# A change to a kernel

A Trainium2 kernel in raw Bass. Each change is traced through the code before it is run; then its result is given, and at the end why.

## The inputs

From the reference program:

~~~python
D_MODEL = 1024
BATCH = 1
SEQ = 1024
DEPTH = 1
DEC_BATCH = 8
DEC_SEQ = 16
PAST_LEN = 256
CHUNK = 64
N_MEM = 256
D_MIX = D_MODEL
D_RWKV = D_MIX // 2
RWKV_HEAD = 64
RWKV_HEADS = D_RWKV // RWKV_HEAD
W_LORA = 64
A_LORA = 64
G_LORA = 128
C_RWKV = 3 * D_RWKV + W_LORA + A_LORA + G_LORA
D_DIFF = D_MIX - D_RWKV
DIFF_HEADS = 4
DIFF_V = D_DIFF // DIFF_HEADS
DIFF_QK = DIFF_V // 2
C_DIFF_QK = DIFF_HEADS * 2 * DIFF_QK
C_DIFF = 2 * C_DIFF_QK + D_DIFF
C_IN = C_RWKV + C_DIFF
MEM_HEADS = 4
MEM_HEAD = D_MODEL // MEM_HEADS
N_GROUPS = 4
EXPERTS_PER_GROUP = 8
N_EXPERTS = N_GROUPS * EXPERTS_PER_GROUP
TOP_K = 2
D_EXPERT = D_MODEL // 2
MOE_BLOCK = 128
Q_BLOCK = 128
DEEPNORM_ALPHA = (2.0 * DEPTH) ** 0.25
DEEPNORM_BETA = (8.0 * DEPTH) ** -0.25
LN_EPS = 1e-5
RMS_EPS = 1e-5
RWKV_GN_EPS = 64e-5
NEG_INF = -1e30
kernel_name = 'hybrid_rwkv7_diffattn_hmoe_stream'
~~~

The reference program's inputs, by name, type and shape:

~~~text
x_prompt: float32 [1, 1024, 1024]
x_sample: float32 [8, 16, 1024]
mem_prompt: float32 [1, 256, 1024]
cache_diff_k: float32 [1, 8, 4, 256, 128]
cache_diff_v: float32 [1, 8, 4, 256, 128]
cache_mem_k: float32 [1, 8, 256, 1024]
cache_mem_v: float32 [1, 8, 256, 1024]
state_rwkv: float32 [1, 8, 8, 64, 64]
state_shift: float32 [1, 8, 1, 1792]
w_in: float32 [1, 1024, 3328]
rwkv_mu: float32 [1, 1792]
rwkv_w0: float32 [1, 512]
rwkv_w2: float32 [1, 64, 512]
rwkv_a0: float32 [1, 512]
rwkv_a2: float32 [1, 64, 512]
rwkv_g2: float32 [1, 128, 512]
rwkv_k_k: float32 [1, 512]
rwkv_k_a: float32 [1, 512]
rwkv_r_k: float32 [1, 8, 64]
rwkv_ln_w: float32 [1, 512]
rwkv_ln_b: float32 [1, 512]
diff_lq1: float32 [1, 64]
diff_lk1: float32 [1, 64]
diff_lq2: float32 [1, 64]
diff_lk2: float32 [1, 64]
diff_subln: float32 [1, 128]
w_out: float32 [1, 1024, 1024]
ln1_g: float32 [1, 1024]
ln1_b: float32 [1, 1024]
mem_wq: float32 [1, 1024, 1024]
mem_wk: float32 [1, 1024, 1024]
mem_wv: float32 [1, 1024, 1024]
mem_wo: float32 [1, 1024, 1024]
ln2_g: float32 [1, 1024]
ln2_b: float32 [1, 1024]
moe_w_group: float32 [1, 1024, 4]
moe_b_group: float32 [1, 4]
moe_w_expert: float32 [1, 1024, 32]
moe_b_expert: float32 [1, 32]
moe_w1: float32 [1, 32, 1024, 512]
moe_w3: float32 [1, 32, 1024, 512]
moe_w2: float32 [1, 32, 512, 1024]
ln3_g: float32 [1, 1024]
ln3_b: float32 [1, 1024]
~~~

## The kernel

This version passes the check below. Parts that the changes do not touch are left out, as marked.

~~~python
from contextlib import ExitStack
import concourse.bass as bass
from concourse import mybir
F32 = mybir.dt.float32
I32 = mybir.dt.int32
U32 = mybir.dt.uint32
ALU = mybir.AluOpType
ACT = mybir.ActivationFunctionType
AX = mybir.AxisListType
ds = bass.ds
P = 128
D = 1024
KT = D // P
SEQ = 1024
PT = SEQ // P
DB, DS = 8, 16
T = SEQ + DB * DS
NT = T // P
CHUNK = 64
# ... lines 20 to 24 left out
PAST = 256
N_MEM = 256
NEG = -1e30
LAM_INIT = 0.2
# ... lines 29 to 35 stand in the diff
            return c.enter_context(nc.sbuf_tensor(name, shape, dt))
        sems = []
        def sem(name):
            sems.append(c.enter_context(nc.semaphore(name)))
            return sems[-1]
        wh = sb("w_head", [P, KT, 3, P])
        qT = sb("qT", [P, T + DS])
        kT = sb("kT", [P, T])
# ... lines 44 to 47 left out
        S = sb("scores", [P, 2, 2, SEQ])
        at = sb("attn", [P, 2, SEQ])
# ... lines 50 to 65 left out
        iota_done, tables = sem("iota_done"), sem("tables_done")
        pj_full, pj_evac = sem("transposed_ready"), sem("transposed_copied")
        s_ready, s_biased, s_exp = sem("scores_ready"), sem("scores_biased"), sem("scores_exp")
        at_ready, pv_done, o_saved = sem("attn_ready"), sem("pv_done"), sem("o_saved")
# ... lines 70 to 76 stand in the diff
        JOBS = NPROJ + sum(groups) + 3
        first_job = [NPROJ + sum(groups[:u]) for u in range(10)]
        CH = T // 3
        block = c.enter_context(nc.Block())
        @block.sync
        def _(sp):
            sp.nop().then_inc(kv_out, 16)
            sp.dma_start(sub[:], io["subln"]).then_inc(consts_in, 16)
            for n, name in enumerate(("diff_lq1", "diff_lk1", "diff_lq2", "diff_lk2")):
                sp.dma_start(lqk[:, n, :], io[name].broadcast_to([P, QK])).then_inc(consts_in, 16)
            with sp.Fori(0, HEADS) as h:
                sp.wait_ge(proj_done, 1 + h)
# ... lines 89 to 98 left out
                sp.dma_start(io["out_diff_k_prompt"][ds(h, 1), :, :].rearrange("o (t p) d -> p (o t) d", p=P),
                             ktok[:, 0:PT, :]).then_inc(kv_out, 16)
                sp.dma_start(io["out_diff_v_prompt"][ds(h, 1), :, :].rearrange("o (t p) d -> p (o t) d", p=P),
                             v[:, 0:PT, :]).then_inc(kv_out, 16)
                sp.dma_start(io["out_diff_k_sample"][ds(h, 1), :, :].rearrange("o p d -> p (o d)"),
                             ktok[:, PT, :]).then_inc(kv_out, 16)
                sp.dma_start(io["out_diff_v_sample"][ds(h, 1), :, :].rearrange("o p d -> p (o d)"),
                             v[:, PT, :]).then_inc(kv_out, 16)
            sp.wait_ge(kv_out, 16 + 64 * HEADS)
        @block.gpsimd
        def _(pool):
            nc.gpsimd.iota(itmp[:, :], pattern=[[-1, SEQ]], base=SEQ - P, channel_multiplier=1).then_inc(iota_done, 1)
            pool.wait_ge(tables, 1)
            for r in range(4):
                q = slice(32 * r, 32 * r + 32)
# ... lines 114 to 119 stand in the diff
            def then(ins):
                chained[0] += 1
                ins.then_inc(dvec, 1)
                dve.wait_ge(dvec, chained[0])
            dve.nop().then_inc(s_biased, 1)
            slope = 8.0 * 2.0 ** -2
            dve.wait_ge(iota_done, 1)
            then(nc.vector.tensor_copy(tabP[:], itmp[:]))
            then(nc.vector.scalar_tensor_tensor(S[:, 0, 0, :], tabP[:], -1.0, tabP[:], ALU.mult, ALU.max))
            ins = nc.vector.tensor_scalar(tabP[:], S[:, 0, 0, :], -slope, None, ALU.mult)
            then(ins)
            nc.vector.memset(tabP[0:CHUNK, SEQ - CHUNK:SEQ], NEG).then_inc(tables, 1)
            dve.wait_ge(iota_done, 5)
            then(nc.vector.tensor_copy(S[:, 0, 0, 0:PAST + DS], itmp[:, 0:PAST + DS]))
            then(nc.vector.scalar_tensor_tensor(S[:, 1, 0, 0:PAST + DS], S[:, 0, 0, 0:PAST + DS], -1.0,
                                                S[:, 0, 0, 0:PAST + DS], ALU.mult, ALU.max))
            then(nc.vector.memset(tabS[:], NEG))
            for g in range(2):
                nc.vector.tensor_scalar(tabS[:, g, 0:PAST], S[:, 1, 0, 0:PAST], -slope, None, ALU.mult)
                for r in range(4):
                    q = slice(32 * r, 32 * r + 32)
                    o = PAST + DS * (4 * g + r)
                    ins = nc.vector.tensor_scalar(tabS[q, g, o:o + DS], S[q, 1, 0, PAST:PAST + DS], -slope, None,
                                                  ALU.mult)
            then(ins)
            then(nc.vector.memset(qT[:, T:T + DS], 0.0))
            dve.wait_ge(consts_in, 80)
            for n in range(2):
                then(nc.vector.tensor_tensor_reduce(sq[:, 0:QK], lqk[:, 2 * n, :], lqk[:, 2 * n + 1, :], 1.0, 0.0,
                                                    ALU.mult, ALU.add, lam[:, n:n + 1]))
            then(nc.vector.tensor_scalar(sub[:], sub[:], 1.0 - LAM_INIT, None, ALU.mult))
            dve.nop().then_inc(tables, 1)
            dve.wait_ge(actc, 1)
            then(nc.vector.tensor_tensor(lam[:, 4:5], lam[:, 3:4], lam[:, 2:3], ALU.subtract))
            then(nc.vector.tensor_scalar(lam[:, 5:6], lam[:, 4:5], -LAM_INIT, None, ALU.add))
            SETUP = chained[0]
            CHAIN = 10 * 2 + 10 * 4 + 3
            with dve.Fori(0, HEADS) as h:
                at_link = [0]
                def link(ins):
                    at_link[0] += 1
                    ins.then_inc(dvec, 1)
                    dve.wait_ge(dvec, CHAIN * h + SETUP + at_link[0])
                def bias_and_max(u):
# ... lines 164 to 167 left out
                    st = stat[:, u % 2, :]
# ... lines 169 to 174 left out
                def combine(u):
                    dve.wait_ge(s_exp, 20 * h + 2 * u + 2)
                    w = width[u]
                    st = stat[:, u % 2, :]
# ... lines 179 to 204 left out
        def _(act):
# ... lines 206 to 208 left out
            with act.Fori(0, HEADS) as h:
# ... lines 210 to 215 left out
                act.wait_ge(kv_out, 16 + 64 * h)
# ... lines 217 to 225 left out
                def exponentials(u):
                    act.wait_ge(s_biased, 1 + 10 * h + u + 1)
                    w, st = width[u], stat[:, u % 2, :]
                    for k in range(2):
                        nc.scalar.activation(S[:, u % 2, k, 0:w], S[:, u % 2, k, 0:w], ACT.Exp, bias=st[:, 2 + k:3 + k],
                                             scale=0.125, accum_out=st[:, 4 + k:5 + k]).then_inc(s_exp, 1)
# ... lines 232 to 252 left out
        def _(pe):
            pe.nop().then_inc(proj_done, 1)
            pe.nop().then_inc(pv_done, 1)
            pe.wait_ge(tables, 2)
            with pe.Fori(0, HEADS) as h:
# ... lines 258 to 279 left out
                for q in range(3):
                    o = bank()
                    for t in range(4 * q, min(4 * q + 4, NT)):
                        mm = nc.tensor.transpose(o[:, (t % 4) * P:(t % 4) * P + P], kT[:, P * t:P * t + P], ident[:])
                        if t == 0:
                            mm.then_inc(proj_done, 1)
# ... lines 286 to 342 left out
    return sems
RH = 8
NB = C_RWKV // P
XW = 1 + SEQ + DB * (DS + 1)
TW = DB * (DS + 1)
DECAY = 0.6065306597126334
def rwkv_projection(nc, xT, pool_dmas, pa_d, io):
    with ExitStack() as c:
        def sb(name, shape, dt=F32):
            return c.enter_context(nc.sbuf_tensor(name, shape, dt))
        sems = []
        def sem(name):
            sems.append(c.enter_context(nc.semaphore(name)))
            return sems[-1]
# ... lines 357 to 364 left out
        block = c.enter_context(nc.Block())
        GROUPS = [(0, HALF), (HALF, HALF), (SEQ, P)]
        @block.sync
        def _(sp):
            sp.nop().then_inc(row_out, 16)
            sp.wait_ge(zero, 1)
            with sp.Fori(0, NB // 2) as i:
                for b in range(2):
                    sp.wait_ge(row_ready, 1 + 2 * i + b + 1)
                    sp.dma_start(pa_d[:, ds(2 * i + b, 1), :].rearrange("p o x -> p (o x)"),
                                   row[:, b, :]).then_inc(row_out, 16)
            sp.wait_ge(row_ready, 1 + NB)
            sp.dma_start(io["out_shift"], last[:]).then_inc(last_out, 16)
            sp.wait_ge(row_out, 16 + 16 * NB)
            sp.wait_ge(last_out, 16)
        @block.gpsimd
        def _(pool):
            nc.gpsimd.memset(row[:, :, 0:1], 0.0).then_inc(zero, 1)
            pool.dma_start(shift[:], io["shiftT"]).then_inc(s_in, 16)
            with pool.Fori(0, NB // 2) as i:
                for b in range(2):
                    pool.wait_ge(full, 1 + 6 * i)
                    pool.dma_start(w[:, b, :, :].rearrange("p k (o n) -> p k o n", o=1),
                                 io["w_in_rwkv"][:, :, ds(2 * i + b, 1), :]).then_inc(w_got[b], 16)
        @block.scalar
        def _(act):
            act.nop().then_inc(row_ready, 1)
            act.wait_ge(s_in, 16)
            with act.Fori(0, NB // 2) as i:
                for b in range(2):
                    act.wait_ge(row_out, 16 + 32 * i)
                    for q, (c0, n) in enumerate(GROUPS):
# ... lines 397 to 399 left out
                        else:
                            dst = row[:, b, 1 + SEQ:XW].rearrange("p (b i) -> p b i", i=DS + 1)
                            src = ps[:, 3 * b + q, 0:n].rearrange("p (b i) -> p b i", i=DS)
                            nc.scalar.copy(dst[:, :, 1:DS + 1], src).then_inc(copied, 1)
                            nc.scalar.copy(last[:, ds(2 * i + b, 1), 1:DB + 1].rearrange("p o b -> p (o b)"),
                                           src[:, :, DS - 1])
# ... lines 406 to 410 left out
        def _(pe):
            pe.nop().then_inc(full, 1)
            with pe.Fori(0, NB // 2) as i:
                for b in range(2):
                    pe.wait_ge(w_got[b], 16 * i + 16)
                    for q, (c0, n) in enumerate(GROUPS):
                        pe.wait_ge(row_ready, 1 + 2 * i)
                        for k in range(KT):
                            mm = nc.tensor.matmul(ps[:, 3 * b + q, 0:n], w[:, b, k, :], xT[:, k, c0:c0 + n],
# ... lines 420 to 426 stand in the diff
        sems = []
        def sem(name):
            sems.append(c.enter_context(nc.semaphore(name)))
            return sems[-1]
        vecs = sb("rwkv_vectors", [P, 6, 4])
        mu = sb("mu", [P, NB])
        w2 = sb("w2_a2", [P, D_RWKV])
# ... lines 434 to 447 stand in the diff
        dec = sb("decay", [P, HALF])
        rate = sb("rate", [P, HALF])
        kk = sb("kk", [P, HALF])
# ... lines 451 to 469 left out
        St = sb("state", [P, 2, 4, 64])
# ... lines 471 to 479 left out
        cin, masks, x_got = sem("rwkv_consts_in"), sem("masks_made"), sem("pa_tile_in")
# ... lines 481 to 494 left out
        o_mm, o_copied = of_group("o_ready"), of_group("o_copied")
        gate, o_fin, o_tr, o_mix = sem("gate_ready"), sem("o_final"), sem("o_turned"), sem("o_in_mix")
        st_out, exq, ab_mm, exv = sem("states_stored"), sem("q_expanded"), sem("ab_ready"), sem("values_expanded")
# ... lines 498 to 504 stand in the diff
            return ap.rearrange("p (g t) -> p g t", g=4)
        def flat(ap):
            return ap.rearrange("p a b -> p (a b)")
# ... lines 508 to 515 left out
        def each_tile(eng, front, solve, tail):
            front(0, 0, 0)
            solve(0, 0, 0)
            with eng.Fori(0, (PT - 2) // 2) as i:
# ... lines 520 to 525 left out
        def _(sp):
            for n, name in enumerate(("w0", "a0", "k_k", "k_a", "r_k")):
                sp.dma_start(vecs[:, n, :], io[name]).then_inc(cin, 16)
            sp.dma_start(mu[:], io["mu"]).then_inc(cin, 16)
            sp.dma_start(w2[0:64, :], io["w2"]).then_inc(cin, 16)
            sp.dma_start(w2[64:P, :], io["a2"]).then_inc(cin, 16)
            sp.dma_start(g2[:], io["g2"]).then_inc(cin, 16)
            sp.dma_start(lnw[:], io["rwkv_ln_w"].broadcast_to([P, D_RWKV])).then_inc(cin, 16)
            sp.dma_start(lnb[:], io["rwkv_ln_b"].broadcast_to([P, D_RWKV])).then_inc(cin, 16)
            sp.dma_start(Ss[:], io["state"]).then_inc(cin, 16)
            with sp.Fori(0, PT) as t:
                sp.wait_ge(x_used, 1 + t)
                sp.dma_start(x[:, :, 0:P + 1], pa_d[:, :, ds(P * t, P + 1)]).then_inc(x_got, 16)
            sp.wait_ge(x_used, 1 + PT)
            sp.dma_start(x[:, :, :], pa_d[:, :, 1 + SEQ:XW]).then_inc(x_got, 16)
            for g in range(2):
                sp.wait_ge(st_new[g], 2 * PT)
            sp.dma_start(io["out_state_prompt"], St[:, 0, :, :]).then_inc(st_out, 16)
            for g in range(2):
                sp.wait_ge(st_new[g], 2 * PT + 2)
            sp.dma_start(io["out_state_sample"], So[:]).then_inc(st_out, 16)
# ... lines 547 to 595 stand in the diff
                        if l == 0:
                            pool.wait_ge(gram_used[g], 4 * t + 4)
                        elif l == 2:
                            pool.wait_ge(x0[g], t + 1)
                        elif l > 2:
                            pool.wait_ge(nx[g], 5 * t + l - 2)
                        nc.gpsimd.tensor_tensor(N[:, g, l % 2, :, :], G[:, g, :, 0, :],
                                                lmask[:, l:l + 1, :].broadcast_to([P, 4, P]),
# ... lines 604 to 607 left out
        def _(dve):
            def chain(signal, before):
                at = [0]
                def link(ins):
                    at[0] += 1
                    ins.then_inc(signal, 1)
                    dve.wait_ge(signal, before + at[0])
                return link
            def shift(t, sample):
                link = chain(fch, 1 + FCH * t)
                if sample:
                    xv = x[:].rearrange("p c (b i) -> p c b i", i=DS + 1)
                    cur, prev = xv[:, :, :, 1:DS + 1], xv[:, :, :, 0:DS]
                    shv = sh[:].rearrange("p c (b i) -> p c b i", i=DS)
# ... lines 622 to 625 left out
                if sample:
                    for n in range(NB):
                        ins = nc.vector.tensor_tensor(shv[:, n], prev[:, n], cur[:, n], ALU.subtract)
                else:
                    ins = nc.vector.tensor_tensor(shv, prev, cur, ALU.subtract)
                link(ins)
                link(nc.vector.tensor_tensor(sh[:], sh[:], bc(mu[:], P), ALU.mult))
                if sample:
                    for n in range(NB):
                        ins = nc.vector.tensor_tensor(shv[:, n], shv[:, n], cur[:, n], ALU.add)
                else:
                    ins = nc.vector.tensor_tensor(shv, shv, cur, ALU.add)
# ... lines 638 to 649 left out
            def channel_values(t, u, sample):
                link = chain(fch, 1 + FCH * t + 6)
                r, k = sh[:, 0:4, :], sh[:, 4:8, :]
                size = DS if sample else CHUNK
# ... lines 654 to 706 left out
            def solve(t, u, sample):
# ... lines 708 to 729 left out
                for g in range(2):
                    dve.wait_ge(qab[g], t + 1)
                    ins = nc.vector.tensor_tensor(QT[:, 2 * g:2 * g + 2, :],
                                                  ps[:, 4 * g + 2, 0:2 * P].rearrange("p (g t) -> p g t", g=2),
                                                  kr[:, u, 2 * g:2 * g + 2, 1, :], ALU.add)
                    if not sample:
                        Wc = g4(W[:, u, :])[:, 2 * g:2 * g + 2, :].rearrange("p g (c i) -> p g c i", i=CHUNK)
                        Wc = Wc[:, :, :, CHUNK - 1:CHUNK]
                        for cc in range(2):
# ... lines 739 to 741 left out
                            ins = nc.vector.tensor_tensor(
# ... lines 743 to 746 left out
                if not sample:
                    for cc in range(2):
                        for g in range(2):
                            dve.wait_ge(st_mm[g], 2 * t + cc + 1)
                            for n in range(2):
# ... lines 752 to 754 left out
                                ins = nc.vector.scalar_tensor_tensor(
# ... lines 756 to 758 left out
                else:
                    link = chain(vch, VCH * t + 2)
                    for q in range(4):
# ... lines 762 to 765 left out
                        for hf in range(2):
# ... lines 767 to 770 left out
                            for z, src in enumerate((bt[:, u, h:h + 1, :], vt[:, u, h:h + 1, :], pg[:, h, 1:2, :])):
                                ins = nc.vector.tensor_tensor(ex[:, z, :, :], src.broadcast_to([P, DB, 64]), seq,
# ... lines 773 to 791 left out
            dve.wait_ge(cin, CONSTS)
            nc.vector.tensor_scalar(vecs[:, 5, :], vecs[:, 3, :], -1.0, 1.0, ALU.mult, ALU.add).then_inc(fch, 1)
            dve.wait_ge(fch, 1)
            dve.wait_ge(masks, MASKS)
            each_tile(dve, front, solve, tail)
        @block.scalar
        def _(act):
# ... lines 799 to 820 left out
            def output(t):
                act.wait_ge(o_tr, t + 1)
                nc.scalar.copy(mixT[:, 0:4, ds(P * t, P)], g4(ps[:, 3, :])).then_inc(o_mix, 1)
# ... lines 824 to 876 left out
            act.wait_ge(masks, MASKS)
# ... lines 878 to 882 left out
        def _(pe):
# ... lines 884 to 894 left out
            def norms(t):
                pe.wait_ge(kk_sq, t + 1)
                nc.tensor.matmul(ps[:, 3, :], pair1[:], t1[:], start=True, stop=True).then_inc(nrm, 1)
# ... lines 898 to 1070 left out
            pe.wait_ge(cin, CONSTS)
            pe.wait_ge(masks, MASKS)
            each_tile(pe, front, solve, tail)
    return sems
# ... lines 1075 to 1079 left out
MAX_BLOCKS = 2 * T // P + EXPERTS
# ... lines 1081 to 1084 left out
def mix_and_norm(nc, mixT, h1_d, io):
    with ExitStack() as c:
        def sb(name, shape, dt=F32):
            return c.enter_context(nc.sbuf_tensor(name, shape, dt))
        def sem(name):
            return c.enter_context(nc.semaphore(name))
# ... lines 1091 to 1095 left out
        st = sb("ln_stats", [P, 3, 16])
        bn = sb("bn_stats", [P, 2, 6])
        ps = c.enter_context(nc.psum_tensor("ps_mix", [P, 3, D], F32))
        cin, w_got = sem("ln1_in"), sem("w_out_in")
        x_got = [sem(f"x_tile_in_{u}") for u in range(3)]
        stored = [sem(f"h1_stored_{u}") for u in range(3)]
        staged, mm_done, ch, var, root = sem("mix_staged"), sem("mix_product"), sem("dve_chain3"), sem("ln1_var"), \
            sem("ln1_sqrt")
        normed, scaled, h_ready = sem("ln1_normed"), sem("ln1_scaled"), sem("h1_ready")
        aggr_begun = sem("ln1_aggregation_begun")
        block = c.enter_context(nc.Block())
        @block.sync
        def _(sp):
            for u in range(3):
                sp.nop().then_inc(stored[u], 16)
            sp.dma_start(w[:], io["w_out"]).then_inc(w_got, 16)
            sp.dma_start(g[:], io["ln1_g"].broadcast_to([P, D])).then_inc(cin, 16)
            sp.dma_start(b[:], io["ln1_b"].broadcast_to([P, D])).then_inc(cin, 16)
            with sp.Fori(0, 3) as i:
                for u in range(3):
                    sp.wait_ge(normed, 1 + 3 * i)
                    sp.dma_start(x[:, u, :], io["x"][ds(3 * P * i + P * u, P), :]).then_inc(x_got[u], 16)
                for u in range(3):
                    sp.wait_ge(h_ready, 3 * i + u + 1)
                    sp.dma_start(h1_d[ds(3 * P * i + P * u, P), :], r[:, u, :]).then_inc(stored[u], 16)
            for u in range(3):
                sp.wait_ge(stored[u], 64)
        @block.gpsimd
        def _(pool):
            pool.wait_ge(cin, 32)
            with pool.Fori(0, 3) as i:
                for u in range(3):
                    pool.wait_ge(mm_done, 1 + 3 * i)
                    nc.gpsimd.tensor_copy(ms[:, u, :, :], mixT[:, :, ds(3 * P * i + P * u, P)]).then_inc(staged, 1)
                for u in range(3):
                    pool.wait_ge(normed, 1 + 3 * i + u + 1)
                    nc.gpsimd.tensor_tensor(r[:, u, :], r[:, u, :], g[:], ALU.mult).then_inc(scaled, 1)
                    pool.wait_ge(scaled, 3 * i + u + 1)
                    nc.gpsimd.tensor_tensor(r[:, u, :], r[:, u, :], b[:], ALU.add).then_inc(h_ready, 1)
        @block.tensor
        def _(pe):
            pe.nop().then_inc(mm_done, 1)
            pe.wait_ge(w_got, 16)
            with pe.Fori(0, 3) as i:
                for u in range(3):
                    pe.wait_ge(staged, 3 * i + u + 1)
                    pe.wait_ge(normed, 1 + 3 * i)
                    for n in range(2):
                        for k in range(KT):
                            mm = nc.tensor.matmul(ps[:, u, HALF * n:HALF * n + HALF], ms[:, u, k, :],
                                                  w[:, k, HALF * n:HALF * n + HALF], start=k == 0, stop=k == KT - 1)
                    mm.then_inc(mm_done, 1)
        @block.scalar
        def _(act):
            with act.Fori(0, 3) as i:
                for u in range(3):
                    act.wait_ge(var, 3 * i + u + 1)
                    nc.scalar.activation(st[:, u, 3:4], st[:, u, 2:3], ACT.Sqrt).then_inc(root, 1)
        @block.vector
        def _(dve):
            dve.nop().then_inc(normed, 1)
            with dve.Fori(0, 3) as i:
                at = [0]
                def link(ins):
                    at[0] += 1
                    ins.then_inc(ch, 1)
                    dve.wait_ge(ch, 15 * i + at[0])
# ... lines 1163 to 1178 left out
def memory_and_router(nc, ident, L, h1_d, h2_d, io):
    with ExitStack() as c:
        def sb(name, shape, dt=F32):
            return c.enter_context(nc.sbuf_tensor(name, shape, dt))
        def sem(name):
            return c.enter_context(nc.semaphore(name))
# ... lines 1185 to 1192 left out
        S = sb("mem_probs", [P, 2 * D])
# ... lines 1194 to 1197 left out
        st = sb("mem_stats", [P, 4, 8])
# ... lines 1199 to 1203 left out
        kv_done, kv_copied, kv_out = sem("mem_product"), sem("mem_copied"), sem("mem_stored")
# ... lines 1205 to 1246 left out
            def _(act):
                for n in range(8):
                    m, h = n // 2 % 2, n % 2
                    act.wait_ge(kv_done, n + 1)
                    dst = (cv[:, 0, m, HALF * h:HALF * h + HALF], mv[:, m, HALF * h:HALF * h + HALF])[n // 4]
                    nc.scalar.copy(dst, pM[:, HALF * (n % 2):HALF * (n % 2) + HALF]).then_inc(kv_copied, 1)
                for n in range(4):
                    act.wait_ge(kv_done, 9 + n)
                    nc.scalar.copy(mkT[:, 2 * n:2 * n + 2, :].rearrange("p k t -> p (k t)"),
                                   pS[:, HALF * n:HALF * n + HALF]).then_inc(kv_copied, 1)
                act.wait_ge(kv_copied, 12)
# ... lines 1258 to 1262 left out
        y_mm, ch, var, root, h_out = sem("wo_product"), sem("dve_chain4"), sem("ln2_var"), sem("ln2_sqrt"), sem("h2_out")
        r_ready, lg_mm, lg_c, pad = sem("h2_ready"), sem("logits_ready"), sem("logits_copied"), sem("pads_zero")
        scaled, normed = sem("ln2_scaled"), sem("ln2_normed")
# ... lines 1266 to 1268 left out
        block = c.enter_context(nc.Block())
# ... lines 1270 to 1282 left out
        def _(sp):
# ... lines 1284 to 1308 left out
            sp.dma_start(h2_d[T:T + 1, :], zero[:]).then_inc(h_out, 16)
            sp.wait_ge(h_out, 16 * (NT + 1))
        @block.gpsimd
        def _(pool):
            nc.gpsimd.memset(qT[:, :, P:P + DS], 0.0).then_inc(pad, 1)
            nc.gpsimd.memset(zero[:], 0.0).then_inc(pad, 1)
            with pool.Fori(0, NT) as t:
                pool.wait_ge(normed, t + 1)
                nc.gpsimd.tensor_tensor(r[:], r[:], g[:], ALU.mult).then_inc(scaled, 1)
                pool.wait_ge(scaled, t + 1)
                nc.gpsimd.tensor_tensor(r[:], r[:], b[:], ALU.add).then_inc(r_ready, 1)
# ... lines 1320 to 1420 left out
        def _(act):
# ... lines 1422 to 1438 left out
            def attend(t, u, sample):
# ... lines 1440 to 1455 left out
                nc.scalar.activation(st[:, 3, 3:4], st[:, 3, 2:3], ACT.Sqrt).then_inc(root, 1)
            each_tile(act, front, attend, turned_h2)
        @block.vector
        def _(dve):
# ... lines 1460 to 1463 left out
            def attend(t, u, sample):
                at = [0]
                def link(ins):
                    at[0] += 1
                    ins.then_inc(ch, 1)
                    dve.wait_ge(ch, VCH * t + at[0])
# ... lines 1470 to 1500 left out
                nc.vector.tensor_scalar(r[:], r[:], st[:, 3, 0:1], st[:, 3, 4:5], ALU.subtract,
                                        ALU.mult).then_inc(normed, 1)
# ... lines 1503 to 1505 left out
def route(nc, L, rt, pool_dmas, io):
    with ExitStack() as c:
        def sb(name, shape, dt=F32):
            return c.enter_context(nc.sbuf_tensor(name, shape, dt))
        def sem(name):
            return c.enter_context(nc.semaphore(name))
# ... lines 1512 to 1517 left out
        both = sb("both_hot", [P, NT, EXPERTS])
# ... lines 1519 to 1527 left out
        fill = sb("empty_rows", [P, MAX_BLOCKS + 2, 3], I32)
        pr = c.enter_context(nc.psum_tensor("ps_rank", [P, HALF], F32))
        pc = c.enter_context(nc.psum_tensor("ps_count", [P, HALF], F32))
        b_in, io_done, ch, ex_in, ex = sem("router_bias_in"), sem("iotas"), sem("dve_chain5"), sem("exp_args"), sem("exps")
# ... lines 1532 to 1534 left out
        block = c.enter_context(nc.Block())
        W = MAX_BLOCKS + 2
        @block.sync
        def _(sp):
            sp.dma_start(bias[:, 0:4], io["b_group"].broadcast_to([P, 4])).then_inc(b_in, 16)
            sp.dma_start(bias[:, 4:LOGITS], io["b_expert"].broadcast_to([P, EXPERTS])).then_inc(b_in, 16)
            sp.wait_ge(fills, 3)
            sp.dma_start(io["slots"].rearrange("(b p) z -> p b z", p=P), fill[:]).then_inc(filled, 16)
            sp.wait_ge(filled, 16)
        @block.gpsimd
        def _(pool):
            nc.gpsimd.iota(ioi[:], pattern=[[1, W]], base=0, channel_multiplier=0).then_inc(io_done, 1)
            nc.gpsimd.iota(tok[:], pattern=[[P, NT]], base=0, channel_multiplier=1).then_inc(io_done, 1)
# ... lines 1548 to 1550 left out
            nc.gpsimd.affine_select(out=upper[:], in_=upper[:], compare_op=ALU.is_ge, fill=0.0, base=-1,
                                    pattern=[[1, P]], channel_multiplier=-1).then_inc(io_done, 1)
            nc.gpsimd.memset(fill[:, :, 0:1], T).then_inc(fills, 1)
            nc.gpsimd.memset(fill[:, :, 1:2], 0).then_inc(fills, 1)
            nc.gpsimd.iota(fill[:, :, 2], pattern=[[P, W]], base=2 * T, channel_multiplier=1).then_inc(fills, 1)
# ... lines 1556 to 1564 left out
        def _(pe):
            pe.wait_ge(io_done, 5)
            pe.wait_ge(hots, 1)
            flat = both[:].rearrange("p t e -> p (t e)")
            nc.tensor.matmul(pr[:, 0:NT * EXPERTS], upper[:], flat, start=True, stop=True)
            nc.tensor.matmul(pc[:, 0:NT * EXPERTS], ones[:], flat, start=True, stop=True).then_inc(ranks, 1)
        @block.scalar
        def _(act):
            act.wait_ge(ex_in, 1)
            nc.scalar.activation(gt[:], gt[:], ACT.Exp)
            nc.scalar.activation(s[:, 5, :], s[:, 5, :], ACT.Exp).then_inc(ex, 1)
        @block.vector
        def _(dve):
            n = [0]
            def link(ins):
                n[0] += 1
                ins.then_inc(ch, 1)
                dve.wait_ge(ch, n[0])
# ... lines 1583 to 1655 left out
def experts(nc, ident, rt, pool_dmas, h2_d, y_d, io):
    with ExitStack() as c:
        def sb(name, shape, dt=F32):
            return c.enter_context(nc.sbuf_tensor(name, shape, dt))
        def sem(name):
            return c.enter_context(nc.semaphore(name))
# ... lines 1662 to 1665 left out
        xT = sb("gathered_T", [P, 2, KT, P])
# ... lines 1667 to 1676 left out
        turned, xT_c, h_mm, sig, hid, y_mm, y_c, ch = (sem(n) for n in (
# ... lines 1678 to 1680 left out
        block = c.enter_context(nc.Block())
# ... lines 1682 to 1684 left out
        def _(sp):
            sp.dma_start(table[:], io["slots"].rearrange("(b p) z -> p b z", p=P)).then_inc(table_in, 16)
            with sp.Fori(0, passes(sp)) as i:
                e = [sp.value_load(rt["block_expert"][0:1, ds(2 * i + u, 1)], min_val=0, max_val=EXPERTS - 1)
                     for u in range(2)]
                for u in range(2):
                    sp.wait_ge(h_mm, 2 * i + u + 1)
                    sp.dma_start(w1[:, u, :, :].rearrange("p k (o n) -> p o k n", o=1),
                                 io["moe_w1"][:, ds(e[u], 1), :, :]).then_inc(w13_in[u], 16)
                    sp.dma_start(w3[:, u, :, :].rearrange("p k (o n) -> p o k n", o=1),
                                 io["moe_w3"][:, ds(e[u], 1), :, :]).then_inc(w13_in[u], 16)
                for u in range(2):
                    sp.wait_ge(y_mm, 4 * i + 2 * u + 2)
                    sp.dma_start(w2[:, u, :, :].rearrange("p k (o n) -> p o k n", o=1),
                                 io["moe_w2"][:, ds(e[u], 1), :, :]).then_inc(w2_in[u], 16)
# ... lines 1700 to 1776 left out
        def _(act):
            def rows(i, u, z):
                act.wait_ge(turned, 1 + 4 * i + 2 * u + z + 1)
                nc.scalar.copy(xT[:, u, 4 * z:4 * z + 4, :].rearrange("p k t -> p (k t)"), pT[:, z, :]).then_inc(xT_c, 1)
            act.nop().then_inc(xT_c, 2)
            for u in range(2):
                for z in range(2):
                    rows(0, u, z)
            with act.Fori(0, passes(act)) as i:
                for u in range(2):
                    act.wait_ge(h_mm, 2 + 2 * i + u + 1)
                    nc.scalar.activation(sg[:, u, :], pH[:, u, 0, :], ACT.Sigmoid).then_inc(sig, 1)
                for u in range(2):
                    for z in range(2):
                        rows(i + 1, u, z)
        @block.vector
        def _(dve):
            dve.nop().then_inc(hid, 1)
            dve.nop().then_inc(y_c, 2)
            with dve.Fori(0, passes(dve)) as i:
                for u in range(2):
                    dve.wait_ge(sig, 2 * i + u + 1)
                    nc.vector.tensor_tensor(sg[:, u, :], sg[:, u, :], pH[:, u, 0, :], ALU.mult).then_inc(ch, 1)
                    dve.wait_ge(ch, 2 * i + u + 1)
# ... lines 1801 to 1808 left out
def combine(nc, h2_d, y_d, io):
    with ExitStack() as c:
        def sb(name, shape, dt=F32):
            return c.enter_context(nc.sbuf_tensor(name, shape, dt))
        def sem(name):
            return c.enter_context(nc.semaphore(name))
# ... lines 1815 to 1817 left out
        st, bn = sb("ln3_stats", [P, 3, 16]), sb("bn_stats3", [P, 2, 6])
        cin = sem("ln3_in")
# ... lines 1820 to 1822 left out
        ch, var, root, normed, scaled, ready = (sem(n) for n in (
            "dve_chain6", "ln3_var", "ln3_sqrt", "ln3_normed", "ln3_scaled", "y_ready"))
        aggr_begun = sem("ln3_aggregation_begun")
        block = c.enter_context(nc.Block())
        @block.sync
        def _(sp):
            for u in range(3):
                sp.nop().then_inc(stored[u], 16)
            sp.dma_start(g[:], io["ln3_g"].broadcast_to([P, D])).then_inc(cin, 16)
# ... lines 1832 to 1838 stand in the diff
                for u in range(3):
                    sp.wait_ge(ready, 3 * i + u + 1)
# ... lines 1841 to 1846 stand in the diff
                for u in range(3):
                    act.wait_ge(var, 3 * i + u + 1)
# ... lines 1849 to 1862 stand in the diff
                    dve.wait_ge(stored[u], 16 * i + 16)
                    link(nc.vector.scalar_tensor_tensor(r[:, u, :], h[:, u, :], ALPHA, ya[:, u, 0, :], ALU.mult,
                                                        ALU.add))
                    link(nc.vector.tensor_tensor(r[:, u, :], r[:, u, :], ya[:, u, 1, :], ALU.add))
                    for n in range(2):
                        ins = nc.vector.bn_stats(bn[:, n, :], r[:, u, HALF * n:HALF * n + HALF])
                    link(ins)
                    dve.nop().then_inc(aggr_begun, 1)
                    link(nc.vector.bn_aggr(st[:, u, 0:2], bn[:].rearrange("p n s -> p (n s)")))
                    link(nc.vector.tensor_scalar(st[:, u, 2:3], st[:, u, 1:2], LN_EPS, None, ALU.add))
# ... lines 1873 to 1883 stand in the diff
        with nc.Block() as block:
            @block.sync
            def _(sp):
                sp.dma_start(xT[:], io["xT"]).then_inc(x_in, 16)
                sp.wait_ge(x_in, 16)
            @block.gpsimd
            def _(pool):
                nc.gpsimd.memset(ident[:], 0.0).then_inc(zeroed, 1)
                pool.wait_ge(zeroed, 1)
                nc.gpsimd.affine_select(out=ident[:], in_=ident[:], compare_op=ALU.not_equal, fill=1.0, base=0,
                                        pattern=[[-1, P]], channel_multiplier=1).then_inc(made, 1)
                pool.wait_ge(made, 1)
    return sems
def clear(nc, sems):
    with nc.Block() as block:
        @block.gpsimd
        def _(pool):
            for s in sems:
                pool.sem_clear(s)
def program(nc, io):
    with ExitStack() as c:
        ident = c.enter_context(nc.sbuf_tensor("ident", [P, P], F32))
        L = c.enter_context(nc.sbuf_tensor("router_logits", [P, NT, LOGITS], F32))
        rt = {
            "slot": c.enter_context(nc.sbuf_tensor("choice_slots", [P, 2, NT], I32)),
            "block_expert": c.enter_context(nc.sbuf_tensor("block_expert", [P, MAX_BLOCKS + 2], I32)),
            "pairs": c.enter_context(nc.sbuf_tensor("block_pairs", [P, 1], I32)),
        }
# ... lines 1912 to 1923 stand in the diff
        route(nc, L, rt, pool_dmas, io)
        experts(nc, ident, rt, pool_dmas, io["h2"], io["y_rows"], io)
        combine(nc, io["h2"], io["y_rows"], io)
def kernel(**inputs):
# ... lines 1928 to 1932 left out
    arrays, io = {}, {}
    def give(name, array):
        array = np.ascontiguousarray(array)
        arrays["in_" + name] = array
        io[name] = nc.dram_tensor("in_" + name, array.shape, mybir.dt.from_np(array.dtype), kind="ExternalInput").ap()
        return io[name]
    def take(name, shape):
        io[name] = nc.dram_tensor(name, shape, F32, kind="ExternalOutput").ap()
    x_all = np.concatenate([a["x_prompt"].reshape(SEQ, D), a["x_sample"].reshape(DB * DS, D)])
    io["xT"] = give("xT_", x_all.T).rearrange("(k p) t -> p k t", p=P)
# ... lines 1943 to 1949 left out
    per_block = lambda v, n: v.reshape(n, P).T
# ... lines 1951 to 1961 left out
    io["pa"] = nc.dram_tensor("pa_rows", (P, NB, XW), F32, kind="Internal").ap()
# ... lines 1963 to 1965 left out
        io[n] = rows(give(n, a[n][0]))
    for n in ("ln1_g", "ln1_b", "ln2_g", "ln2_b", "ln3_g", "ln3_b"):
        give(n, a[n])
    io["memT"] = rows(give("memT", a["mem_prompt"][0].T))
# ... lines 1970 to 1986 left out
        io[n] = io[n + "_rows"].rearrange("(m p) n -> p m n", p=P)
# ... lines 1988 to 1996 left out
    sample = lambda o: o.reshape(HEADS, DB, DS, P).transpose(1, 0, 2, 3)[None]
# ... lines 1998 to 2003 left out
~~~

## The check

Each version is built for the chip and then run in the instruction-level simulator with its race detector on. The run must end, and the outputs must be finite and agree with the reference within bounds. A version can fail by a data race, a semaphore race, a deadlock, NaN or inf, wrong values, a read of memory that it has not written, or a refusal by the build. The simulator fills memory that was never written with NaN and refuses most reads of bytes that still belong to an earlier tile. The race detector takes semaphore waits and drains, with what follows from them, as order. Queue order serves between TensorE's matmuls and transposes, except in the row-tile case below; on another engine it does not order a compute instruction's write after an earlier compute instruction's read, whatever the distance. It also counts as data races, when nothing orders them, two engines on one PSUM bank and 32-partition quadrant, reads included; two matmuls from different row tiles of one tiling mode into one bank and quadrant; and two Pool instructions in which different Q7 cores both read or both write the same 16 partitions, the cores being counted from each operand's start partition. A wait on an engine's compute instruction covers its earlier compute instructions. Most reads of SBUF or PSUM bytes last written under another tensor's name are refused, padding included.

## Change 1, to the kernel above

~~~diff
--- before.py
+++ after.py
@@ -29,7 +29,51 @@
 ALPHA = 2.0 ** 0.25
 LN_EPS = 1e-5
 HALF = 512
-def attention_heads(nc, xT, mixT, ident, io):
+def rwkv_masks(nc, pool, masks, fixed):
+    pair1, hone, i64, cmask, lmask, notfirst, oneseq, colseq = (fixed[n] for n in (
+        "pair1", "hone", "i64", "cmask", "lmask", "notfirst", "oneseq", "colseq"))
+    made = [0]
+    def then(ins):
+        made[0] += 1
+        ins.then_inc(masks, 1)
+        pool.wait_ge(masks, made[0])
+    def keep(ap, pattern, base, mult, cmp=ALU.is_ge, fill=0.0):
+        then(nc.gpsimd.affine_select(out=ap, in_=ap, compare_op=cmp, fill=fill, base=base, pattern=pattern,
+                                     channel_multiplier=mult))
+    def blocks(ap, size):
+        v = ap.rearrange("p (b i) -> p b i", i=size)
+        keep(v, [[-size, P // size], [0, size]], 0, 1)
+        keep(v, [[size, P // size], [0, size]], size - 1, -1)
+    for m, size in ((cmask[0], CHUNK), (cmask[1], DS)):
+        for n, (value, strict) in enumerate(((-1.0, 1), (1.0, 0), (1.0, 1), (1.0, 0))):
+            then(nc.gpsimd.memset(m[:, n, :], value))
+            keep(m[:, n, :], [[1, P]], -strict, -1)
+            blocks(m[:, n, :], size)
+    for l in range(6):
+        s = 1 << l
+        then(nc.gpsimd.memset(lmask[:, l, :], 1.0))
+        blocks(lmask[:, l, :], 2 * s)
+        v = lmask[:, l, :].rearrange("p (b i) -> p b i", i=2 * s)
+        keep(v, [[2 * s, P // (2 * s)], [0, 2 * s]], s - 1, -1)
+        keep(v, [[0, P // (2 * s)], [1, 2 * s]], -s, 0)
+    for m, size in ((notfirst[0], CHUNK), (notfirst[1], DS)):
+        then(nc.gpsimd.memset(m[:], 1.0))
+        then(nc.gpsimd.memset(m[:].rearrange("p (b i) -> p b i", i=size)[:, :, 0:1], 0.0))
+    then(nc.gpsimd.memset(pair1[:], 1.0))
+    blocks(pair1[:], 64)
+    then(nc.gpsimd.memset(hone[:], 1.0))
+    keep(hone[:], [[-64, 2]], 0, 1)
+    keep(hone[:], [[64, 2]], 63, -1)
+    then(nc.gpsimd.memset(i64[:], 0.0))
+    keep(i64[:], [[-1, 64]], 0, 1, ALU.not_equal, 1.0)
+    keep(i64[:], [[-1, 64]], -64, 1, ALU.not_equal, 1.0)
+    then(nc.gpsimd.memset(oneseq[:], 1.0))
+    keep(oneseq[:], [[-DS, DB]], 0, 1)
+    keep(oneseq[:], [[DS, DB]], DS - 1, -1)
+    then(nc.gpsimd.memset(colseq[:], 1.0))
+    keep(colseq[:], [[-DS, DB], [1, P]], 0, 0)
+    keep(colseq[:], [[DS, DB], [-1, P]], DS - 1, 0)
+def attention_heads(nc, xT, mixT, ident, fixed, io):
     c = ExitStack()
     with c:
         def sb(name, shape, dt=F32):
@@ -70,7 +114,7 @@
         dvec, actc = sem("dve_chain"), sem("lambda_exps")
         rms_var, rms_sqrt, o_scaled = sem("rms_var"), sem("rms_sqrt"), sem("o_scaled")
         bias_begun, scores_begun = sem("bias_begun"), sem("scores_begun")
-        proj_done, kv_out = sem("projections_done"), sem("kv_stored")
+        proj_done, kv_out, masks = sem("projections_done"), sem("kv_stored"), sem("rwkv_masks_made")
         width = [P * (u + 1) for u in range(PT)] + [384, 384]
         groups = [-(-w // HALF) for w in width]
         NPROJ = 12
@@ -114,6 +158,8 @@
                 nc.gpsimd.iota(itmp[q, 0:PAST], pattern=[[-1, PAST]], base=PAST, channel_multiplier=1)
                 nc.gpsimd.iota(itmp[q, PAST:PAST + DS], pattern=[[-1, DS]], base=0,
                                channel_multiplier=1).then_inc(iota_done, 1)
+            pool.wait_ge(iota_done, 5)
+            rwkv_masks(nc, pool, masks, fixed)
         @block.vector
         def _(dve):
             chained = [0]
@@ -420,7 +466,7 @@
                                                   start=k == 0, stop=k == KT - 1)
                         mm.then_inc(full, 1)
     return sems
-def rwkv(nc, mixT, ident, pa_d, io):
+def rwkv(nc, mixT, ident, fixed, pa_d, io):
     with ExitStack() as c:
         def sb(name, shape, dt=F32):
             return c.enter_context(nc.sbuf_tensor(name, shape, dt))
@@ -434,14 +480,8 @@
         g2 = sb("g2", [P, D_RWKV])
         lnw = sb("gn_w", [P, D_RWKV])
         lnb = sb("gn_b", [P, D_RWKV])
-        pair1 = sb("pair_ones", [P, P])
-        hone = sb("head_ones", [P, 2])
-        i64 = sb("ident_64_twice", [P, 64])
-        cmask = [sb(f"causal_{n}", [P, 4, P]) for n in ("prompt", "sample")]
-        lmask = sb("level_masks", [P, 6, P])
-        notfirst = [sb(f"not_first_{n}", [P, HALF]) for n in ("prompt", "sample")]
-        oneseq = sb("rows_of_sequence", [P, DB])
-        colseq = sb("cols_of_sequence", [P, DB, P])
+        pair1, hone, i64, cmask, lmask, notfirst, oneseq, colseq = (fixed[n] for n in (
+            "pair1", "hone", "i64", "cmask", "lmask", "notfirst", "oneseq", "colseq"))
         x = sb("pa_tile", [P, NB, TW])
         sh = sb("shifted", [P, NB, P])
         low = sb("lora_in", [P, 2, 2, P])
@@ -498,7 +538,7 @@
         ab_used, state_seen = sem("ab_used"), sem("state_seen")
         block = c.enter_context(nc.Block())
         CONSTS = 16 * 12
-        MASKS = 82
+        MASKS = 1
         def bc(vec, n):
             return vec.rearrange("p (g o) -> p g o", o=1).broadcast_to([P, vec.shape[1], n])
         def g4(ap):
@@ -547,49 +587,7 @@
             sp.wait_ge(st_out, 32)
         @block.gpsimd
         def _(pool):
-            made = [0]
-            def then(ins):
-                made[0] += 1
-                ins.then_inc(masks, 1)
-                pool.wait_ge(masks, made[0])
-            def keep(ap, pattern, base, mult, cmp=ALU.is_ge, fill=0.0):
-                then(nc.gpsimd.affine_select(out=ap, in_=ap, compare_op=cmp, fill=fill, base=base, pattern=pattern,
-                                             channel_multiplier=mult))
-            def blocks(ap, size):
-                v = ap.rearrange("p (b i) -> p b i", i=size)
-                keep(v, [[-size, P // size], [0, size]], 0, 1)
-                keep(v, [[size, P // size], [0, size]], size - 1, -1)
-            for m, size in ((cmask[0], CHUNK), (cmask[1], DS)):
-                for n, (value, strict) in enumerate(((-1.0, 1), (1.0, 0), (1.0, 1), (1.0, 0))):
-                    then(nc.gpsimd.memset(m[:, n, :], value))
-                    keep(m[:, n, :], [[1, P]], -strict, -1)
-                    blocks(m[:, n, :], size)
-            for l in range(6):
-                s = 1 << l
-                then(nc.gpsimd.memset(lmask[:, l, :], 1.0))
-                blocks(lmask[:, l, :], 2 * s)
-                v = lmask[:, l, :].rearrange("p (b i) -> p b i", i=2 * s)
-                keep(v, [[2 * s, P // (2 * s)], [0, 2 * s]], s - 1, -1)
-                keep(v, [[0, P // (2 * s)], [1, 2 * s]], -s, 0)
-            for m, size in ((notfirst[0], CHUNK), (notfirst[1], DS)):
-                then(nc.gpsimd.memset(m[:], 1.0))
-                then(nc.gpsimd.memset(m[:].rearrange("p (b i) -> p b i", i=size)[:, :, 0:1], 0.0))
-            then(nc.gpsimd.memset(pair1[:], 1.0))
-            blocks(pair1[:], 64)
-            then(nc.gpsimd.memset(hone[:], 1.0))
-            keep(hone[:], [[-64, 2]], 0, 1)
-            keep(hone[:], [[64, 2]], 63, -1)
-            then(nc.gpsimd.memset(i64[:], 0.0))
-            keep(i64[:], [[-1, 64]], 0, 1, ALU.not_equal, 1.0)
-            keep(i64[:], [[-1, 64]], -64, 1, ALU.not_equal, 1.0)
-            then(nc.gpsimd.memset(oneseq[:], 1.0))
-            keep(oneseq[:], [[-DS, DB]], 0, 1)
-            keep(oneseq[:], [[DS, DB]], DS - 1, -1)
-            then(nc.gpsimd.memset(colseq[:], 1.0))
-            keep(colseq[:], [[-DS, DB], [1, P]], 0, 0)
-            keep(colseq[:], [[DS, DB], [-1, P]], DS - 1, 0)
-            then(nc.gpsimd.memset(St[:, 0, :, :], 0.0))
-            assert made[0] == MASKS, made[0]
+            nc.gpsimd.memset(St[:, 0, :, :], 0.0).then_inc(masks, 1)
             def levels(t, u, sample):
                 for l in range(last_level(sample) + 1):
                     for g in range(2):
@@ -1832,7 +1830,7 @@
             sp.dma_start(b[:], io["ln3_b"].broadcast_to([P, D])).then_inc(cin, 16)
             with sp.Fori(0, 3) as i:
                 for u in range(3):
-                    sp.wait_ge(normed, 1 + 3 * i)
+                    sp.wait_ge(normed, 3 * i + u + 1)
                     sp.dma_start(h[:, u, :], h2_d[ds(3 * P * i + P * u, P), :]).then_inc(h_in[u], 16)
                     sp.dma_start(ya[:, u, :, :], y_d[ds(6 * P * i + 2 * P * u, 2 * P), :].rearrange(
                         "(p z) n -> p z n", z=2)).then_inc(y_in[u], 16)
@@ -1841,6 +1839,16 @@
                     sp.dma_start(io["out_y"][ds(3 * P * i + P * u, P), :], r[:, u, :]).then_inc(stored[u], 16)
             for u in range(3):
                 sp.wait_ge(stored[u], 64)
+        LINKS = 18
+        @block.gpsimd
+        def _(pool):
+            pool.wait_ge(cin, 32)
+            with pool.Fori(0, 3) as i:
+                for u in range(3):
+                    pool.wait_ge(normed, 3 + 3 * i + u + 1)
+                    nc.gpsimd.tensor_tensor(r[:, u, :], r[:, u, :], g[:], ALU.mult).then_inc(scaled, 1)
+                    pool.wait_ge(scaled, 3 * i + u + 1)
+                    nc.gpsimd.tensor_tensor(r[:, u, :], r[:, u, :], b[:], ALU.add).then_inc(ready, 1)
         @block.scalar
         def _(act):
             with act.Fori(0, 3) as i:
@@ -1849,14 +1857,13 @@
                     nc.scalar.activation(st[:, u, 3:4], st[:, u, 2:3], ACT.Sqrt).then_inc(root, 1)
         @block.vector
         def _(dve):
-            dve.nop().then_inc(normed, 1)
-            dve.wait_ge(cin, 32)
+            dve.nop().then_inc(normed, 3)
             with dve.Fori(0, 3) as i:
                 at = [0]
                 def link(ins):
                     at[0] += 1
                     ins.then_inc(ch, 1)
-                    dve.wait_ge(ch, 24 * i + at[0])
+                    dve.wait_ge(ch, LINKS * i + at[0])
                 for u in range(3):
                     dve.wait_ge(h_in[u], 16 * i + 16)
                     dve.wait_ge(y_in[u], 16 * i + 16)
@@ -1873,11 +1880,9 @@
                     dve.nop().then_inc(var, 1)
                     dve.wait_ge(root, 3 * i + u + 1)
                     link(nc.vector.reciprocal(st[:, u, 4:5], st[:, u, 3:4]))
-                    link(nc.vector.tensor_scalar(r[:, u, :], r[:, u, :], st[:, u, 0:1], st[:, u, 4:5], ALU.subtract,
-                                                 ALU.mult))
-                    dve.nop().then_inc(normed, 1)
-                    link(nc.vector.tensor_tensor(r[:, u, :], r[:, u, :], g[:], ALU.mult))
-                    nc.vector.tensor_tensor(r[:, u, :], r[:, u, :], b[:], ALU.add).then_inc(ready, 1)
+                    nc.vector.tensor_scalar(r[:, u, :], r[:, u, :], st[:, u, 0:1], st[:, u, 4:5], ALU.subtract,
+                                            ALU.mult).then_inc(normed, 1)
+                assert at[0] == LINKS
 def setup(nc, xT, ident, io):
     with nc.semaphore("x_in") as x_in, nc.semaphore("zeroed") as zeroed, nc.semaphore("ident_made") as made:
         sems = [x_in, zeroed, made]
@@ -1912,12 +1917,25 @@
         pool_dmas = {n: c.enter_context(nc.semaphore(n)) for n in (
             "w_even_in", "w_odd_in", "shift_loaded", "slots_scattered", "rows_in_0", "rows_in_1",
             "outputs_scattered_0", "outputs_scattered_1")}
-        with nc.sbuf_tensor("mixT", [P, KT, T], F32) as mixT:
+        with ExitStack() as first_half:
+            def sb(name, shape):
+                return first_half.enter_context(nc.sbuf_tensor(name, shape, F32))
+            mixT = sb("mixT", [P, KT, T])
+            fixed = {
+                "pair1": sb("pair_ones", [P, P]),
+                "hone": sb("head_ones", [P, 2]),
+                "i64": sb("ident_64_twice", [P, 64]),
+                "cmask": [sb(f"causal_{n}", [P, 4, P]) for n in ("prompt", "sample")],
+                "lmask": sb("level_masks", [P, 6, P]),
+                "notfirst": [sb(f"not_first_{n}", [P, HALF]) for n in ("prompt", "sample")],
+                "oneseq": sb("rows_of_sequence", [P, DB]),
+                "colseq": sb("cols_of_sequence", [P, DB, P]),
+            }
             with nc.sbuf_tensor("xT", [P, KT, T], F32) as xT:
                 sems = setup(nc, xT, ident, io)
-                sems += attention_heads(nc, xT, mixT, ident, io)
+                sems += attention_heads(nc, xT, mixT, ident, fixed, io)
                 sems += rwkv_projection(nc, xT, pool_dmas, io["pa"], io)
-            sems += rwkv(nc, mixT, ident, io["pa"], io)
+            sems += rwkv(nc, mixT, ident, fixed, io["pa"], io)
             clear(nc, sems)
             mix_and_norm(nc, mixT, io["h1"], io)
         memory_and_router(nc, ident, L, io["h1"], io["h2"], io)
~~~

### Trace

1. The hunks in order.
   - New `rwkv_masks`: the mask-building Pool code, moved to a function that writes `pair1`, `hone`, `i64`, `cmask`, `lmask`, `notfirst`, `oneseq`, `colseq` and counts on a `masks` argument.
   - `attention_heads`: takes `fixed` and adds semaphore `rwkv_masks_made`. Its Pool stream ends with `pool.wait_ge(iota_done, 5)` and the call.
   - `rwkv`: takes the eight names from `fixed`; `MASKS` goes from 82 to 1; of the mask-building code its Pool stream keeps only the `St` memset.
   - `combine`: the load wait becomes `3 * i + u + 1`; a new Pool stream multiplies by `g` and adds `b`; `normed` starts at 3; the DVE loses `cin` and two operations; `LINKS` is 18.
   - `program`: `mixT` and the fixed tensors live in one `first_half` stack.

2. Are the moved masks complete? The counts are: `cmask`, 2 × 4 × (1 + 1 + 2) = 32; `lmask`, 6 × (1 + 2 + 2) = 30; `notfirst` 4; `pair1`, `hone`, `i64`, `oneseq` and `colseq` 3 each, 15. That makes 81, and the `St` memset was the 82nd, which agrees with the old assertion. All names the function uses (`P`, `CHUNK`, `DS`, `DB`, `ALU`) are module-level or arguments. The instruction bodies are the same.

3. Mask order on Pool. Each `then` increments `masks` and waits for `made[0]`, so every memset is finished before the select that rewrites it. The Trainium skill's GPSIMD page says that consecutive Pool instructions are no barrier between Q7 cores, so the neighbours need a look. The instructions in front are the iotas on `itmp[q, ...]`, which start at partitions 0, 32, 64 and 96, while the masks start at 0. Could cores counted from different starts overlap? `iota_done` receives 1 from the first iota and 1 from the last of each of four rounds, so 5 means all of them are complete. `pool.wait_ge(iota_done, 5)` stands directly in front of the call, and separates the two groups.

4. Does the longer Pool stream block attention? The DVE waits for `iota_done` 1 and 5, both raised before the masks. Pool's `tables` wait of 1 is met by the DVE's memset after the first iota. No printed wait in attention depends on the masks, so there is no cycle.

5. Readers of the masks in `rwkv`. Writer and reader use the same tensor objects, allocated once in `first_half`, which outlives attention, projection and `rwkv`. Another tensor cannot take their bytes meanwhile. Is there order between the last mask write and PE, DVE and Pool reads two blocks later? Pool's final `wait_ge(masks, 81)` precedes its end of the attention block, and the blocks are sequential. `setup` hands over `ident` in just this manner: `pool.wait_ge(made, 1)` last, then readers in the next block with no semaphore. The order holds as it does for `ident`.

6. `MASKS = 1`. The memset of `St[:, 0, :, :]` increments `rwkv`'s own `masks` (`sem("masks_made")`), and DVE, ACT and PE wait for 1. The count matches, so no hang. Pool itself no longer waits after the memset, but its printed work writes `N` from `G` and `lmask`, not `St`; all of these start at partition 0. Lines 604 to 607 are unseen. The SP store of `St` waits for `st_new`, which follows DVE updates that follow the mask wait.

7. Space. The fixed tensors take 512 + 8 + 256 + 4096 + 3072 + 4096 + 32 + 4096 = 16168 bytes per partition before padding. In `rwkv` the sum is unchanged. In attention they join `mixT` and `xT`, 36864 each. The printed attention buffers (`wh` 12288, `qT` 4672, `kT` 4608, `S` 16384, `at` 8192) come to about 46 KB, giving about 136 KB; lines 44 to 47 and 50 to 65 are unseen, so the total cannot be formed, but it is far from 208 KiB for what is printed. `mix_and_norm` gains the same 16 KB beside a much smaller set.

8. `combine`, DVE count. Links per tile: the scalar-tensor-tensor, the add, `bn_stats`, `bn_aggr`, the epsilon add and the reciprocal, 6. Three tiles give 18 = `LINKS`, so the assertion passes. The old count of 8 × 3 = 24 agrees.

9. `combine`, values of `normed`.
   - Trip 0: the nop gives 3; SP loads need 1, 2, 3 and go at once. Tile 0's `tensor_scalar` raises 4; Pool's first wait is 3 + 0 + 0 + 1 = 4. Tiles 1 and 2 give 5 and 6.
   - Trip 1: loads need 4, 5, 6, each the matching tile of trip 0; Pool needs 7, 8, 9.
   - Trip 2: loads need 7 to 9, Pool 10 to 12; the final value is 12.

   All increments come from the DVE in sequence, so no other increment can meet a wait early. Completion of tile u's normalisation also covers its earlier reads of `h` and `ya`, so the reload is safe.

10. `combine`, Pool and store. `scaled` after the multiply reaches 3i + u + 1, which is the wait before the add; the add reads `r` only then. `ready` reaches 3i + u + 1 for SP's store. `stored[u]` begins at 16; the DVE needs 16i + 16 before rewriting `r[:, u]`, so trip 1 needs 32, the completed store of trip 0. SP's last wait of 64 is 16 + 3 × 16. `scaled` already exists in the semaphore tuple.

11. The removed DVE waits. `cin` guarded only `g` and `b`, now read by Pool alone after `pool.wait_ge(cin, 32)`, two DMAs of 16. The normalising `tensor_scalar` has lost its link. May the next trip's `bn_aggr` overwrite `st[:, u, 0:2]` while it still reads? Queue order does not help there, but the next tile's first `link` waits on a later DVE instruction and so covers it; in trip i + 1 the `h_in[u]` wait also follows a load that waited for `normed`. `bn` is shared, and its `bn_aggr` is still linked. ACT's rewrite of `st[:, u, 3:4]` follows `var`, raised after those links.

12. Legality. Both Pool operands are fp32 in SBUF, as in `mix_and_norm`; PSUM is not touched. One more semaphore is made and it enters the list that `clear` handles. The core has 256; the total cannot be counted from the printed lines.

13. Weighing. No fault emerged. The riskiest new access is the unlinked `tensor_scalar` on `r` and `st`, closed by `.then_inc(normed, 1)` with Pool's wait of `3 + 3 * i + u + 1` and SP's `3 * i + u + 1`. Next is the cross-block use of the masks, closed by the sequential blocks, as for `ident`. The remaining risk lies in unseen lines: space in attention and the semaphore total. The forecast is a pass.

Verdict before the run: it passes the check (chance of passing: 90 in 100).

### Result

The version passed the check.

## Why change 1 passed

A near version failed with a data race:

~~~text
RaceCondition: Serialization hazard (Pool instruction with Q7 core 0 writing SBUF partitions 32-47 then Pool instruction with Q7 core 2 writing SBUF partitions 32-47): the earlier instruction is Pool instruction #13 and engine Pool is only synchronized with Pool instructions through #9 when the current instruction issues; two Q7 cores both reading, or both writing, the same 16 SBUF partitions at the same time can corrupt data and hang the Pool engine (seen on trn2 hardware). Make the Pool engine wait for the earlier instruction's completion before it issues the current one.
Earlier instruction:
[cut]
~~~

From that version to this one:

~~~diff
--- before.py
+++ after.py
@@ -159,4 +159,5 @@
                 nc.gpsimd.iota(itmp[q, PAST:PAST + DS], pattern=[[-1, DS]], base=0,
                                channel_multiplier=1).then_inc(iota_done, 1)
+            pool.wait_ge(iota_done, 5)
             rwkv_masks(nc, pool, masks, fixed)
         @block.vector
~~~

One place easy to break was the new junction on the Pool queue: iotas on `itmp[q, ...]` start at partitions 0, 32, 64 and 96, while the mask memsets and selects start at 0. The message counts Q7 cores from each operand's start. Core 0 of the round at 32 writes partitions 32-47; core 2 of an instruction starting at 0 writes the same 16.

`pool.wait_ge(iota_done, 5)` keeps it right. The first iota gives 1, and the last iota of each of four rounds gives 1, so 5 needs all of them; the stated check lets a wait on a compute instruction cover the engine's earlier compute instructions.

The near version differs only by that line. Its message has exactly this pair of cores, with Pool synchronised through #9 but not #13. The pair is likely an iota of the `r = 1` round and the first memset, `m[:, n, :]`; the message is cut before naming them. The waits inside `then` come after each mask instruction and so cannot protect the first.

The deciding rule is the message's. The Trainium skill's GPSIMD page supports it: consecutive Pool instructions are no barrier between cores. The near version on a chip: not run.

The trace in hindsight. The forecast was right. Step 3 decided it, asking whether differently started cores overlap and closing it with the count 1 + 4 = 5.

Two phrases were too wide. Step 4: "No printed wait in attention depends on the masks"; Pool's own `pool.wait_ge(masks, made[0])` does, though no other engine's printed wait does, so no cycle follows. Step 6: "Pool itself no longer waits after the memset"; only the `masks` wait went, and waits on `gram_used`, `x0` and `nx` remain.

Step 7's totals recount, but its attention space and its "much smaller set" in `mix_and_norm` (lines 1091 to 1095) rested on left-out lines, as did step 12's semaphore total and step 6's on lines 604 to 607. The pass settles these doubts for this build and simulator.

To carry over. When Pool work that starts at partition 0 is appended behind Pool work on 32-partition slices, check for a wait on the completion of the last slices before the first new instruction, because waits chained after the new instructions do not cover that junction.
